# A change to a kernel

A Trainium2 kernel in raw Bass. Each change is traced through the code before it is run; then its result is given, and at the end why.

## The inputs

From the reference program:

~~~python
D_MODEL = 1024
BATCH = 1
SEQ = 256
DEPTH = 2
GRID_W = 64
CTX_LEN = 256
BRANCH_WIDTH = D_MODEL // 2
N_BRANCH = 3
HEAD_DIM = 64
NA_HEADS = BRANCH_WIDTH // HEAD_DIM
NA_KH_MAX = 8
NA_KW = 16
ROPE_THETA = 10000.0
NEG_INF = -1e30
POOL_WINDOWS = (2, 4, 8, 16)
POOL_GROUPS = len(POOL_WINDOWS)
POOL_GROUP_DIM = BRANCH_WIDTH // POOL_GROUPS
HY_ORDER = 2
HY_SHORT = 3
HY_EMB_DIM = 33
HY_FILTER_HIDDEN = 64
HY_MIN_DECAY = math.log(1e-2) / 0.3
HY_MAX_DECAY = math.log(1e-2) / 1.5
N_EXPERTS = 16
N_GROUPS = 4
EXPERTS_PER_GROUP = N_EXPERTS // N_GROUPS
TOP_K = 2
EXPERT_FF = D_MODEL // 2
N_MOD = 6
RMS_EPS = 1e-6
POOL_OFF = 3 * BRANCH_WIDTH
HY_OFF = POOL_OFF + BRANCH_WIDTH
GATE_OFF = HY_OFF + (HY_ORDER + 1) * BRANCH_WIDTH
IN_WIDTH = GATE_OFF + N_BRANCH * D_MODEL
kernel_name = 'hybrid_natten_pool_hyena_moe_dit'
~~~

The reference program's inputs, by name, type and shape:

~~~text
x: float32 [1, 256, 1024]
c: float32 [1, 1024]
ctx: float32 [1, 256, 1024]
c_ctx: float32 [1024]
norm1_g: float32 [2, 1024]
norm2_g: float32 [2, 1024]
w_mod: float32 [2, 1024, 6144]
b_mod: float32 [2, 6144]
w_in: float32 [2, 1024, 6656]
rpb: float32 [2, 8, 15, 31]
pool_w: float32 [2, 4, 128, 128]
pool_scale: float32 [2, 512]
hy_short_w: float32 [2, 3, 1536]
hy_short_b: float32 [2, 1536]
hy_w1: float32 [2, 33, 64]
hy_b1: float32 [2, 64]
hy_freq: float32 [2, 64]
hy_w2: float32 [2, 64, 64]
hy_b2: float32 [2, 64]
hy_w3: float32 [2, 64, 2048]
hy_skip: float32 [2, 2, 512]
w_branch: float32 [2, 3, 512, 1024]
w_out: float32 [2, 1024, 1024]
w_router: float32 [1024, 16]
router_bias: float32 [16]
w_gate_e: float32 [2, 16, 1024, 512]
w_up_e: float32 [2, 16, 1024, 512]
w_down_e: float32 [2, 16, 512, 1024]
final_g: float32 [1024]
~~~

## The kernel

This version passes the check below. Parts that the changes do not touch are left out, as marked.

~~~python
from contextlib import ExitStack
import concourse.bass as bass
from concourse import mybir
P = 128
D = 1024
DK = D // P
SEQ = 256
CTX = 256
NT = SEQ + CTX
DEPTH = 2
BW = D // 2
BK = BW // P
# ... lines 13 to 20 left out
MOD_T = N_MOD * DK
# ... lines 22 to 34 left out
RS = 3
RW = 2048
WS = 4
AHEAD = 2
MOD_C = 24
IN_C = 14
MERGE_C = 18
OUT_C = 4
# ... lines 43 to 47 left out
HALVES = 2 * (IN_C + 2 * MERGE_C // 3 + OUT_C)
C_G1, C_G2, C_BMOD = 0, 8, 16
C_PS = C_BMOD + MOD_T
C_TAP = C_PS + BK
# ... lines 52 to 54 left out
C_N = C_FILT + 3
IN_ORDER = [8, 9, 10, 11, 12, 13, 6, 7, 0, 1, 2, 3, 4, 5]
# ... lines 57 to 62 stand in the diff
TWO_PI = 6.283185307179586
def build(nc, a, out):
    ctx = ExitStack()
    with ctx:
        def sb(name, shape, dt=F32):
            return ctx.enter_context(nc.sbuf_tensor(name, shape, dt))
        def sem(name):
            return ctx.enter_context(nc.semaphore(name))
        def sems(name, n=DEPTH):
            return [sem(f"{name}{i}") for i in range(n)]
        def both(name):
            return [sem(name)] * DEPTH
        def tcols(l):
            return NT if l == 0 else SEQ
        def streams(l):
            return 2 if l == 0 else 1
# ... lines 79 to 83 left out
        ring_r = nc.alloc_sbuf_tensor_at("ring_parts", [P, RS, RW], F32R, offset=ring_at)
# ... lines 85 to 98 left out
        ident, perm, tri, ones = (square[:, i, :] for i in range(4))
# ... lines 100 to 120 left out
        def area(o, n):
            assert o + n <= MIX
            return mix[:, o:o + n]
        ys = area(0, 6144).rearrange("p (n c t) -> p n c t", n=3, c=BK)
        qT = ys[:, 0]
        ys_pool = ys[:, 1]
# ... lines 127 to 132 left out
        ys_hi = [mix_r[:, 10240:10240 + 12 * t].rearrange("p (n c t) -> p n c t", n=3, c=BK) for t in (NT, SEQ)]
        ys_lo = mix_r[:, 0:6144].rearrange("p (n c t) -> p n c t", n=3, c=BK)
        wb_hi = mix_r[:, 20480:22528]
        ctx_in, ctx_hi, ctx_lo = (v[:, :, SEQ:NT] for v in (xT, h_hi, h_lo))
        def in_context(l, at):
            return l == 1 and order[at][0] == "merge" and order[at][2] % 6 == 4
        mg_hi = [mix_r[:, 10240:10240 + 8 * t].rearrange("p (k t) -> p k t", k=DK) for t in (NT, SEQ)]
        mg_lo = mix_r[:, 0:4096].rearrange("p (k t) -> p k t", k=DK)
        merged = area(6144, 4096).rearrange("p (k t) -> p k t", k=DK)
# ... lines 142 to 148 stand in the diff
        def by_layer(name, n, rows=P):
            return [area(p[name], n)[0:rows] for p in places]
# ... lines 151 to 160 left out
        mrow = work[:, 3072:4096].rearrange("p (i c) -> p i c", i=2)
# ... lines 162 to 173 left out
        rtmp = area(16384, 512).rearrange("p (i t) -> p i t", i=2)
        rope = area(16896, 512).rearrange("p (i t) -> p i t", i=2)
# ... lines 176 to 181 left out
        gate_t = work[:, 0:1024].rearrange("p (i t) -> p i t", i=2)
# ... lines 183 to 191 left out
        share2 = area(5504, 16).rearrange("p (b x) -> p b x", x=2)
        share = area(5568, 8)
# ... lines 194 to 199 stand in the diff
        cnt_u, over_idx = counts[:, 0:1], counts[:, 1:2]
        wsel = sb("wsel", [P, 2, 4])
# ... lines 202 to 234 left out
        bank = [ctx.enter_context(nc.psum_tensor(f"bank{i}", [P, 512], F32)) for i in range(8)]
# ... lines 236 to 240 left out
        ring_used = sem("ring_used")
        w_h = sem("weight_half_leading")
        w_l = sem("weight_half_split")
        w_u = sem("weight_half_used")
# ... lines 245 to 253 left out
        m_ev = both("mod_rows_copied")
# ... lines 255 to 265 left out
        j_pe = sems("proj_products")
        j_c = both("conv_centre")
        j_d = sems("proj_taken_dve")
        j_a = both("proj_taken_act")
        pw_pe = both("pool_products")
        pw_a = both("pool_scaled")
# ... lines 272 to 292 left out
        g_yl = sem("branch_in_split")
        g_wc = sem("branch_weights_beside_ring")
        g_wh = sem("branch_weights_leading")
        g_wl = sem("branch_weights_split")
        g_pe = sems("merge_products")
        g_t = both("gate_tanh")
# ... lines 299 to 358 left out
        def mbank(i):
            return bank[5 + i % 2]
# ... lines 361 to 381 left out
        def merge_chunk(m):
            n, r = divmod(m, DK)
            return 6 * n + 3 * (r // 4) + 2 * (r % 4 // 2)
        order = [("mod", 0, k) for k in range(DK)]
        for l in range(DEPTH):
            order.append(("in", l, 0))
            for g in range(2 * IN_C - AHEAD):
                if g % 2 == 0:
# ... lines 390 to 405 stand in the diff
            n = (4, 8)[l]
            return i if s == 0 else n + (s - 1) * (n + n // 2) + i
# ... lines 408 to 411 left out
        def expert_chunk(l):
            pieces = {}
# ... lines 414 to 425 left out
        def full_at(idx):
            return 16 * (idx // RS + 1)
# ... lines 428 to 430 left out
        def _(sp):
# ... lines 432 to 449 left out
            def expert_load(l, c):
# ... lines 451 to 477 left out
                src = a[name][l, e].rearrange("(p k) n -> p (k n)", p=P)[:, h * 2048:(h + 1) * 2048]
                sp.dma_start(raw(l, c), src).then_inc(x_full[piece_sem(l, c)], 16)
            def filter_tables(l):
                if l == 0:
                    sp.dma_start(cc[:, 0, :], a["c_cols"]).then_inc(s_ldf[l], 16)
                    sp.dma_start(par[0][:], a["par0"]).then_inc(s_ldf[l], 16)
                for dst, src in ((fz[l], a["filter_in"]), (fw1[l], a["hy_w1"][l]), (fw2[l], a["hy_w2"][l])):
                    sp.dma_start(dst, src).then_inc(s_ldf[l], 16)
                if l == 0:
                    sp.dma_start(square[:], a["square"]).then_inc(s_ld, 16)
                    sp.dma_start(xT[:], a["x_cols"]).then_inc(s_ld, 16)
# ... lines 489 to 501 left out
            def mod_piece(p):
                if p:
                    sp.wait_ge(m_us, p)
                else:
# ... lines 506 to 513 stand in the diff
                for at in range(lo, before_experts[l]):
                    kind, ll, i = order[at]
                    if at == lo and l == 0:
                        filter_tables(l)
                    if at == lo + RS * (1 - l):
                        filter_transforms(l)
                    if at == at_of[("in", l, 1)]:
                        tables(l)
                    if kind == "mod":
                        k = 1
                        src = a["w_mod"][ll, i % DK * P:(i % DK + 1) * P, i // DK * RW:(i // DK + 1) * RW]
                        src = src.rearrange("p (k n) -> p k n", k=1)
                    else:
                        src, k = chunk_src(l, i + {"in": 0, "merge": IN_C, "out": IN_C + MERGE_C}[kind])
                    if kind == "merge" and in_context(l, at):
                        sp.wait_ge(ring_full[at % RS], full_at(at - RS))
                        if i < 6:
                            sp.wait_ge(n_x, 3 * DK)
                        else:
                            sp.wait_ge(ring_used, direct_to[at - 6])
                        for x in range(2):
                            sp.dma_start(ctx_in[:, 4 * x:4 * x + 4], src[:, :, x * SEQ:(x + 1) * SEQ]).then_inc(g_wc, 16)
                        sp.nop().then_inc(ring_full[at % RS], 16)
                        continue
                    slot_free(at)
                    sp.dma_start(rview(at % RS, k), src).then_inc(ring_full[at % RS], 16)
                    for p in mod_behind.get(at, []):
                        mod_piece(p)
                    if l and kind == "merge" and i in once_behind:
                        expert_load(l, once_behind.index(i))
                if l + 1 < DEPTH:
                    sp.wait_ge(g_pe[l], 6 * DK)
                    filter_tables(l + 1)
                for c in range(len(once) if l else 0, EXP_C):
                    expert_load(l, c)
                sp.wait_ge(q_ix[l], l + 1)
                most = sp.value_load(cnt_u[0:1, 0:1], min_val=0, max_val=NT)
                sp.wait_ge(x_hd[l], 16 * l + 1)
                with sp.If(most > CAP[l]):
                    X = CAP[0] // CAP[l]
                    with sp.Fori(0, tcols(l) // CAP[l] - 1) as r:
                        with sp.Fori(0, E_N // X) as q:
# ... lines 556 to 573 left out
        def _(pool):
            for l in range(DEPTH):
                T = tcols(l)
                nt = T // P
                def trail(q, slot, x, raw):
                    pool.wait_ge(w_h, q + 1)
# ... lines 580 to 591 stand in the diff
                        pool.wait_ge(y_z[l], 2 * streams(l) * BK)
# ... lines 593 to 601 stand in the diff
                for m in range(AHEAD, DK):
                    trail(q0 + m0 + 3 * DK + m, m % WS, m % 2, at_of[("out", l, m // 2)] % RS)
# ... lines 604 to 610 left out
                def gather(e, dst, done):
                    pool.indirect_dma_start(
                        out=dst, out_offset=None, in_=h_rows[l][0:tcols(l), :],
                        in_offset=bass.IndirectOffsetOnAxis(ap=e, axis=0)).then_inc(done, 16)
# ... lines 615 to 677 left out
            for k in range(GAINS):
                pool.wait_ge(z_x[DEPTH - 1], 16 * (DEPTH - 1) + 2 * (k + 1))
                pool.tensor_scalar(gained[:, k, :], xT[:, k, 0:SEQ], fin_g[:, k:k + 1], None, ALU.mult).then_inc(n_x, 1)
        @block.tensor
        def _(pe):
            mm = nc.tensor.matmul
# ... lines 684 to 688 left out
            def norm_sum_added(inst, cols):
                pe.wait_ge(n_ad, inst // 2 + 1)
                mm(norm_bank(inst)[:, 0:cols], ones, nrm[:, 1, 0:cols], start=True, stop=True).then_inc(n_mm, 1)
            def mm3(dst, stat, mov, start, stop):
                first = mm(dst, stat[0], mov[0], start=start, stop=False)
                mm(dst, stat[1], mov[0], start=False, stop=False)
                return first, mm(dst, stat[0], mov[1], start=False, stop=stop)
# ... lines 696 to 702 stand in the diff
                if i == 2 and k == 0:
                    pe.wait_ge(m_tk[l], 3 * l + 1)
                if l:
                    pe.wait_ge(s_lds, transforms_to(0) + 16 * (DK * i + k + 1))
                    w = mod_next
                else:
                    at = at_of[("mod", l, DK * i + k)]
                    pe.wait_ge(ring_full[at % RS], full_at(at))
                    w = ring[:, at % RS]
                for c in range(4):
                    last = mm(mbank(i)[32 * c:32 * c + 32, :], csil[:, k, :], w[:, c * 512:(c + 1) * 512],
                              start=k == 0, stop=k == DK - 1)
                last.then_inc(m_us if l else ring_used, 1)
            def filter_in(l, i):
                if i == 0:
                    pe.wait_ge(s_ldf[l], 16 * (8 if l else 5))
                    mm(bank[2][0:HY_H, 0:SEQ], fw1[l], fz[l], start=True, stop=True).then_inc(f_p[l], 1)
                else:
                    pe.wait_ge(f_a[l], 6 * l + 1)
                    mm(bank[3][0:HY_H, 0:SEQ], fw2[l], fhid[l][1], start=True, stop=True).then_inc(f_p[l], 1)
# ... lines 723 to 777 left out
            for l in range(DEPTH):
                T = tcols(l)
                S = streams(l)
                q0 = l * HALVES
                def w_part(slot, k):
                    return w_hi[:, slot, k, :], w_lo[:, slot, k, :]
                def h_part(k, c0, c1):
                    return h_hi[:, k, c0:c1], h_lo[:, k, c0:c1]
                if l:
                    for k in range(DK):
# ... lines 788 to 805 stand in the diff
                        first, last = mm3(bank[6 + j % 2][:, 0:256].rearrange("p (x n) -> p x n", x=2),
# ... lines 807 to 823 stand in the diff
                        pe.wait_ge(f_d[l], 10 * l + 10)
                    elif g >= 2:
# ... lines 826 to 828 left out
                    proj_tile(g)
                    if g == 1:
                        spectra_a(l, 1)
                    elif g == 2:
                        spectra_b(l, 1)
                    if l == 0 and g in MOD_AFTER:
                        i, k = divmod(2 * MOD_AFTER[g], DK)
                        for h in range(2):
                            mod(l, 1 + i, k + h)
# ... lines 838 to 844 stand in the diff
                       ).then_inc(pw_pe[l], 1)
                pe.wait_ge(pw_a[l], 4 * l + BK)
                n = 0
                for o in range(HY_O):
                    for s in range(S):
# ... lines 850 to 852 left out
                        for j in range(2):
# ... lines 854 to 866 stand in the diff
                                for f in range(2):
                                    last = mm(bank[4 + c // 2][:, c % 2 * SEQ + i * P:c % 2 * SEQ + (i + 1) * P],
# ... lines 869 to 878 stand in the diff
                        if u >= 2:
# ... lines 880 to 888 stand in the diff
                def scores(v):
# ... lines 890 to 894 left out
                    if s == 0:
                        for h, rows in enumerate(halves):
                            mm(b[h][:, 0:SEQ], qrot[rows, c, x * P:(x + 1) * P], krot[rows, c, :], start=True, stop=True)
                    for h, rows in enumerate(halves):
                        mm(b[h][:, SEQ:NT] if s == 0 else b[h][:, 0:SEQ], qT[rows, c, s * SEQ + x * P:s * SEQ + (x + 1) * P],
                           kT[rows, c, SEQ:NT], start=True, stop=True).then_inc(a_sc[l], 1)
# ... lines 901 to 923 left out
                for v in range(U + 1):
                    if v + 2 < U:
                        scores(v + 2)
                    if v < U:
# ... lines 928 to 975 stand in the diff
                    if m >= 2:
# ... lines 977 to 979 left out
                    for k in range(DK):
                        if m == 0:
                            pe.wait_ge(h_l, 2 * DK * l + DK + k + 1)
                        first, last = mm3(bank[m % 2][:, 0:T], w_part(m % WS, k), (mg_hi[l][:, k, 0:T], mg_lo[:, k, 0:T]),
                                          k == 0, k == DK - 1)
                        if k == 0 and m:
                            first.then_inc(w_u, 1)
# ... lines 987 to 993 stand in the diff
                norm_sum_added(2 * l + 1, T)
                nt = T // P
                pe.wait_ge(q_io[l], 32 * (l + 1))
                for k in range(DK):
# ... lines 998 to 1000 left out
                    last = mm(bank[7][0:E_N, 0:T], wrt[:, k, :], hTs[2 * l + 1][:, k, 0:T], start=k == 0, stop=k == DK - 1)
# ... lines 1002 to 1275 left out
        def _(act):
# ... lines 1277 to 1312 left out
            def lead_h(inst, k):
                act.wait_ge(n_h, inst * DK + k + 1)
                act.wait_ge(n_c[0], inst * DK + k + 1)
                A(h_hi[:, k, :], hTs[inst][:, k, :], ACT.Copy).then_inc(h_h, 1)
# ... lines 1317 to 1319 left out
            def mod_rows(l, i):
                if l:
# ... lines 1322 to 1328 stand in the diff
                    act.wait_ge(m_co[l], 3 * l + 1)
                A(mrow[:, i % 2, :], mbank(i)[:, :], ACT.Copy).then_inc(m_ev[l], 1)
# ... lines 1331 to 1333 left out
            def spectrum_a(l, o):
                act.wait_ge(f_p[l], 8 * l + 4 + 3 * o)
                A(spec[:, o, 0, :], bank[2][:, :], ACT.Copy)
                A(spec[:, o, 1, :], bank[3][:, :], ACT.Copy).then_inc(f_a[l], 1)
            def spectrum_b(l, o):
                act.wait_ge(f_p[l], 8 * l + 5 + 3 * o)
                A(spec[:, o, 2, :], bank[2][:, :], ACT.Copy).then_inc(act_c, 1)
                A(spec[:, o, 3, :], bank[3][:, :], ACT.Copy)
                act.wait_ge(act_c, 2 * l + o + 1)
                A(spec[0:1, o, 2, :], bank[4][0:1, :], ACT.Copy).then_inc(f_a[l], 1)
            act.wait_ge(s_ldf[0], 16 * 5)
            A(cc[:, 1, :], cc[:, 0, :], ACT.Exp, scale=-1.0).then_inc(s_c, 1)
# ... lines 1346 to 1355 left out
            for l in range(DEPTH):
                T = tcols(l)
# ... lines 1358 to 1360 left out
                def lead(q, slot, x, raw, full):
                    act.wait_ge(ring_full[raw], full)
                    if not isinstance(q, int) or q >= WS:
                        act.wait_ge(w_u, q - (WS - 1))
                    A(w_hi[:, slot], rview(raw, 8)[:, :, x * P:(x + 1) * P], ACT.Copy).then_inc(w_h, 1)
                def lead_in(q):
                    at = half_at(l, q)
                    lead(q0 + q, q % WS, q % 2, at % RS, full_at(at))
# ... lines 1369 to 1376 left out
                for g in range(12):
                    lead_in(g + AHEAD)
                    act.wait_ge(j_pe[l], g + 1)
# ... lines 1380 to 1382 left out
                    A(dst, bank[g % 2][:, 0:T], ACT.Identity, scale=pc[:, C_TAP + 12 + g:C_TAP + 13 + g],
                      bias=pc[:, C_SB + g:C_SB + g + 1]).then_inc(j_c[l], 1)
                    if g == 1:
                        spectrum_a(l, 1)
                    elif g == 2:
                        spectrum_b(l, 1)
                    if l == 0 and g in (7, 11):
                        mod_rows(l, g // 7 if g == 7 else 2)
                for g in range(12, 16):
                    lead_in(g + AHEAD)
                for c in range(BK):
                    act.wait_ge(pw_pe[l], 4 * l + c + 1)
                    A(ys_pool[:, c, 0:T], bank[c][:, 0:T], ACT.Copy, scale=pc[:, C_PS + c:C_PS + c + 1]
                      ).then_inc(pw_a[l], 1)
                done = [16]
                def take_tiles(n):
# ... lines 1399 to 1413 stand in the diff
                    done[0] += n
                for n in range(2 * S):
                    if n:
                        act.wait_ge(y_f[l], 16 * l + 4 * n)
# ... lines 1418 to 1424 stand in the diff
                    w = NT if units[v][2] == 0 else SEQ
                    for h in range(2):
# ... lines 1427 to 1440 left out
                def attended(v):
# ... lines 1442 to 1444 left out
                    A(qT[:, c, col:col + P], bank[6 + v % 2][:, 0:P], ACT.Copy).then_inc(a_o[l], 1)
# ... lines 1446 to 1460 left out
                def branch_in(n, h):
                    at = at_of[("merge", l, 6 * n + 3 * h + 1)]
                    if l and h:
                        act.wait_ge(g_wc, 32 * (n + 1))
                    else:
                        act.wait_ge(ring_full[at % RS], full_at(at))
                    if l == 0 and n + h:
                        act.wait_ge(g_pe[l], 2 * DK * n + 8 * h - 1)
                    elif l and n:
                        act.wait_ge(g_pe[l], 2 * DK * (n - 1) + 8 * h + 7)
                    if l and h:
                        A(ctx_hi, ctx_in, ACT.Copy).then_inc(g_wh, 1)
                    else:
                        A(wb_hi, ring[:, at % RS], ACT.Copy).then_inc(g_wh, 1)
# ... lines 1475 to 1478 left out
                for n in range(3):
                    for m in range(DK):
                        if l == 0 and m % 4 == 0:
                            branch_in(n, m // 4)
                        q = n * DK + m + AHEAD
                        if q < 3 * DK:
# ... lines 1485 to 1494 stand in the diff
                            branch_in(n + 1, 0)
                        if m and n == 2:
# ... lines 1497 to 1507 stand in the diff
                    if m >= 4:
                        norm_square(2 * l + 1, T, S, m - 4)
                    if l + 1 < DEPTH and m in (4, 6):
                        filter_sin(l + 1, m // 6)
                def split(c):
# ... lines 1513 to 1515 left out
                    A(xhi[c % XH], raw(0, c), ACT.Copy).then_inc(x_wh, 1)
# ... lines 1517 to 1608 left out
        def _(dve):
            V = nc.vector
            chain = [0]
            def link(ins, n=1):
                chain[0] += n
                ins.then_inc(dve_c, 1)
                dve.wait_ge(dve_c, chain[0])
# ... lines 1616 to 1738 left out
            for l in range(DEPTH):
                T = tcols(l)
# ... lines 1741 to 1840 left out
                for i, (src, dst) in enumerate(((qT, qrot), (kT, krot))):
# ... lines 1842 to 1848 stand in the diff
                units = units_of[l]
# ... lines 1850 to 1904 left out
                for n in range(3):
                    for m in range(DK):
                        if l == 0 and m % 4 == 0:
                            branch_in(n, m // 4)
                        dve.wait_ge(g_t[l], 3 * DK * l + n * DK + m + 1)
                        dve.wait_ge(g_pe[l], n * (2 * DK) + 2 * m + 2)
# ... lines 1911 to 1920 left out
                        elif l and m == 6 and n < 2:
                            branch_in(n + 1, 0)
                        if m and n == 2:
# ... lines 1924 to 1930 stand in the diff
                    inst = 2 * l + 1
# ... lines 1932 to 1940 left out
                for m in range(DK):
                    dve.wait_ge(o_pe[l], DK * l + m + 1)
                    for s in range(S):
# ... lines 1944 to 1950 stand in the diff
                    if m >= 3:
# ... lines 1952 to 2259 left out
    perm = np.zeros((P, P))
# ... lines 2261 to 2299 left out
def kernel(x, c, ctx, c_ctx, norm1_g, norm2_g, w_mod, b_mod, w_in, rpb, pool_w, pool_scale,
# ... lines 2301 to 2323 left out
    data["rpb_win"] = pad[:, :, 5 - r + slot, 63 + k - q].reshape(DEPTH, HEADS, P, 6, GRID)
    data["fin_g"] = cols(final_g)
    data["w_router"] = np.asarray(w_router).reshape(DK, P, E_N).transpose(1, 0, 2)
    data["router_bias"] = np.broadcast_to(np.asarray(router_bias), (P, E_N))
    for name, v in (("w_mod", w_mod), ("w_in", w_in), ("pool_w", pool_w), ("hy_w1", hy_w1), ("hy_w2", hy_w2),
# ... lines 2329 to 2335 stand in the diff
        arrays[f"in_{name}"] = v
        aps[name] = nc.dram_tensor(f"in_{name}", v.shape, mybir.dt.from_np(v.dtype), kind="ExternalInput").ap()
# ... lines 2338 to 2341 left out
~~~

## The check

Each version is built for the chip and then run in the instruction-level simulator with its race detector on. The run must end, and the outputs must be finite and agree with the reference within bounds. A version can fail by a data race, a semaphore race, a deadlock, NaN or inf, wrong values, a read of memory that it has not written, or a refusal by the build. The simulator fills memory that was never written with NaN and refuses most reads of bytes that still belong to an earlier tile.

## Change 1, to the kernel above

~~~diff
--- before.py
+++ after.py
@@ -57,6 +57,10 @@
 GATE_C0 = 14
 MOD_AFTER = {g: p for p, g in enumerate((1, 3, 4, 6, 7, 8, 10, 11))}
 MOD_COLS = {8: 1, 12: 2}
+PRE = [6, 3]
+TAKEN = 16 + PRE[0]
+SHORT, LONG = 0.36, 0.68
+ROOM = dict(start=(9.5, 11.0), rows=1.4, spectra=10.5, inverse=7.5)
 GAINS = 4
 POOL_PAD = 8
 POOL_L = SEQ + 2 * POOL_PAD
@@ -142,7 +146,7 @@
         hTs = [area(10240, 2048 if inst == 3 else 4096).rearrange("p (k t) -> p k t", k=DK) for inst in range(5)]
         cc = area(5376, 6 * DK).rearrange("p (i k) -> p i k", i=3)
         mod_next = area(16384, 2048)
-        mrow_next = area(19968, 512)
+        mrows_next = [area(o, 512) for o in (19968, 19968, 14336)]
         places = [dict(w3s=0, decay=2048, fz=3072, fw1=3328, fw2=3392, fhid=4096, fang=4864, fpm=6144, fraw=8192),
                   dict(w3s=4096, decay=6144, fz=14336, fw1=14592, fw2=14656, fang=14720, fhid=15232, fpm=12288,
                        fraw=18432, late_fpm=8192, late_fraw=0, late_fhid=22016)]
@@ -194,6 +198,8 @@
         pair = area(5584, 8).rearrange("p (i j x) -> p i j x", i=2, j=2)
         y_hi, y_lo = mix_r[:, 15360:16384], mix_r[:, 16384:17408]
         token_of, token_of_zeros = mix_r[:, 5888:6144], mix_r[:, 5888:6400]
+        ahead = sb("gates_ahead", [P, max(PRE[0] * NT, PRE[1] * SEQ)])
+        gates_ahead = [ahead[:, 0:PRE[l] * t].rearrange("p (m t) -> p m t", m=PRE[l]) for l, t in enumerate((NT, SEQ))]
         tidx = sb("tidx", [P, 64], U32)
         didx = sb("didx", [P, 2, 4], U32)
         counts = sb("counts", [P, 2], U32)
@@ -390,16 +396,35 @@
                     order.append(("in", l, (g + AHEAD) // 2))
                 if l == 0 and g in MOD_AFTER:
                     order += [("mod", l, DK + 2 * MOD_AFTER[g] + h) for h in range(2)]
-            order += [("merge", l, i) for i in range(MERGE_C)] + [("out", l, i) for i in range(OUT_C)]
+            first = sorted({merge_chunk(m) for m in range(PRE[l])})
+            order += [("merge", l, i) for i in first + [i for i in range(MERGE_C) if i not in first]]
+            order += [("out", l, i) for i in range(OUT_C)]
             assert len(order) == before_experts[l]
         assert len(order) == MOD_C + DEPTH * (IN_C + MERGE_C + OUT_C)
         at_of = {c: p for p, c in enumerate(order)}
         split_c = [kind in ("in", "out") or kind == "merge" and i % 3 != 1 for kind, _, i in order]
         def half_at(l, q):
-            return at_of[("in", l, q // 2)] if q < 2 * IN_C else at_of[("merge", l, 0)]
-        def fill(l, where):
-            k = 2 // streams(l)
-            return (k, 2 * k, k)[where]
+            return at_of[("in", l, q // 2)] if q < 2 * IN_C else at_of[("merge", l, merge_chunk(q - 2 * IN_C))]
+        def step_us(l, u):
+            return LONG if 4 <= u < 8 or l == 0 and not 8 <= u < 16 else SHORT
+        def fill_plan(l):
+            sizes = [step_us(l, u) for u in range(16 + PRE[l]) for _ in range(DK)]
+            rooms = [ROOM["start"][l]]
+            for n in range(2 * streams(l)):
+                rooms += [ROOM["rows"], ROOM["spectra"], ROOM["inverse"]]
+            plan, at = [], 0
+            for room in rooms:
+                n = 0
+                while at < len(sizes) and room > 0:
+                    room -= sizes[at]
+                    at, n = at + 1, n + 1
+                plan.append(n)
+            left = len(sizes) - at
+            return plan, [left * (u + 1) // 8 - left * u // 8 for u in range(8)]
+        def taken_by(l):
+            plan, swaps = fill_plan(l)
+            ends = [sum(plan[:3 * n + 1]) // DK for n in range(2 * streams(l) + 1)]
+            return [b - a for a, b in zip([0] + ends[1:], ends[1:])] + [16 + PRE[l] - ends[-1]]
         halves_to = [2 * sum(split_c[:i + 1]) for i in range(len(order))]
         direct_to = [i + 1 - sum(split_c[:i + 1]) for i in range(len(order))]
         def gate_up_chunk(l, s, i):
@@ -506,8 +531,10 @@
                     sp.wait_ge(a_o[0], len(units_of[0]))
                 i, k = divmod(p, DK)
                 sp.dma_start(mod_next, a["w_mod"][1, k * P:(k + 1) * P, i * RW:(i + 1) * RW]).then_inc(s_lds, 16)
-            mod_behind = {at_of[("merge", 0, 0)] + 6 * n + i: [8 * n + k for k in ks] for n in range(3)
-                          for i, ks in ((2, (0,)), (3, (1, 2, 3)), (5, (4,)), (6, (5, 6, 7)))}
+            base = at_of[("merge", 0, 0)]
+            mod_behind = {base + 5: [0], base + 6: [1, 2, 3], base + 8: [4], base + 9: [5, 6, 7], base + 11: [8],
+                          base + 12: [9, 10, 11], base + 14: [12], base + 15: [13, 14, 15], base + 17: [16],
+                          base + 18: [17, 18, 19], base + 19: [20, 21], base + 20: [22], base + 21: [23]}
             once_behind = (6, 9, 12)
             for l in range(DEPTH):
                 lo = before_experts[l - 1] if l else 0
@@ -580,12 +607,18 @@
                     pool.tensor_tensor(w_lo[:, slot], rview(raw, 8)[:, :, x * P:(x + 1) * P],
                                        w_hi[:, slot].bitcast(F32), ALU.subtract).then_inc(w_l, 1)
                 q0 = l * HALVES
-                for q in range(2 * IN_C + AHEAD):
+                def trail_ahead(q):
                     trail(q0 + q, q % WS, q % 2, half_at(l, q) % RS)
+                early = 2 * IN_C + AHEAD + max(0, sum(taken_by(l)[:-1]) - 16 - 1)
+                for q in range(early):
+                    trail_ahead(q)
                 pool.wait_ge(y_m[l], 8 * l + 4 * streams(l))
                 pool.dma_start(rope, a["rope"]).then_inc(r_ld[l], 16)
                 pool.dma_start(colmask, a["colmask"]).then_inc(r_ld[l], 16)
                 for c in range(BK):
+                    if c == 2:
+                        for q in range(early, 2 * IN_C + AHEAD + PRE[l]):
+                            trail_ahead(q)
                     if c >= 2:
                         pool.wait_ge(a_mx[l], 2 * ((c - 2) * 2 * streams(l) + 2))
                     else:
@@ -593,9 +626,12 @@
                     pool.dma_start(bias[:, c % 2], a["rpb_win"][l, 2 * c:2 * c + 2].rearrange("h p s j -> p h s j")
                                    ).then_inc(b_ld[l][c % 2], 16)
                 m0 = 2 * IN_C
-                with pool.Fori(0, 3) as n:
+                for m in range(PRE[l] + AHEAD, DK + AHEAD):
+                    trail_ahead(m0 + m)
+                with pool.Fori(0, 2) as n:
                     for m in range(AHEAD, DK + AHEAD):
-                        trail(n * DK + (q0 + m0 + m), m % WS, m % 2, (at_of[("merge", l, 0)] + merge_chunk(m)) % RS)
+                        trail(n * DK + (q0 + m0 + DK + m), m % WS, m % 2,
+                              (at_of[("merge", l, 6)] + merge_chunk(m)) % RS)
                 pool.wait_ge(h_l, 2 * DK * l + DK + 4)
                 pool.dma_start(wrt, a["w_router"]).then_inc(q_io[l], 16)
                 pool.dma_start(iota, a["iota"]).then_inc(q_io[l], 16)
@@ -696,7 +732,7 @@
             def mod_columns(l, i):
                 pe.wait_ge(m_ev[l], 3 * l + i + 1)
                 for x in range(4):
-                    rows = mrow_next if l else mrow[:, i % 2]
+                    rows = mrows_next[i] if l else mrow[:, i % 2]
                     last = tp(mbank(i)[:, x * P:(x + 1) * P], rows[:, x * P:(x + 1) * P], ident)
                 last.then_inc(m_co[l], 1)
             def mod(l, i, k):
@@ -788,18 +824,24 @@
                         norm_sum(2 * l, NT, k)
                     pe.wait_ge(z_x[l - 1], 16 * l)
                     filters(l, 1)
-                def proj_tile(g):
-                    cols = NT if g >= 20 else T
+                def proj_steps(g):
+                    cols = NT if 20 <= g < 24 else T
+                    q = g if g < 24 else g - 4
                     b = bank[g % 2 if g < 12 else g % 4 if g < 16 else 6 + g % 2]
-                    pe.wait_ge(w_l, q0 + g + 1)
+                    pe.wait_ge(w_l, q0 + q + 1)
                     for k in range(DK):
                         if g == 0:
                             pe.wait_ge(h_l, 2 * DK * l + k + 1)
-                        first, last = mm3(b[:, 0:cols], w_part(g % WS, k), h_part(k, 0, cols), k == 0, k == DK - 1)
+                        first, last = mm3(b[:, 0:cols], w_part(q % WS, k), h_part(k, 0, cols), k == 0, k == DK - 1)
                         if g and k == 0:
-                            first.then_inc(w_u, 1)
-                    last.then_inc(j_pe[l], 1)
-                def value_tile(i, j):
+                            first.then_inc(w_u, 2 if g == 32 else 1)
+                        if k == DK - 1:
+                            last.then_inc(j_pe[l], 1)
+                        yield
+                def proj_tile(g):
+                    for _ in proj_steps(g):
+                        pass
+                def value_steps(i, j):
                     pe.wait_ge(w_l, q0 + 24 + 2 * i + 2)
                     for k in range(DK):
                         w = [v[:, 2 * i:2 * i + 2, k, :] for v in (w_hi, w_lo)]
@@ -807,17 +849,19 @@
                                           h_part(k, j * P, (j + 1) * P), w, k == 0, k == DK - 1)
                         if j + k == 0:
                             first.then_inc(w_u, 2 if i else 1)
-                    last.then_inc(j_pe[l], 1)
-                done = [0]
-                def fill_tiles(n):
-                    for u in range(done[0], done[0] + n):
+                        if k == DK - 1:
+                            last.then_inc(j_pe[l], 1)
+                        yield
+                def all_fill_steps():
+                    for u in range(16 + PRE[l]):
                         if u >= 2:
-                            pe.wait_ge(j_a[l], 16 * l + u - 1)
-                        if u < 8:
-                            proj_tile(16 + u)
-                        else:
-                            value_tile((u - 8) // 4, u % 4)
-                    done[0] += n
+                            pe.wait_ge(j_a[l], TAKEN * l + u - 1)
+                        yield from value_steps((u - 8) // 4, u % 4) if 8 <= u < 16 else proj_steps(16 + u)
+                steps = all_fill_steps()
+                plan, swap_plan = fill_plan(l)
+                def fill_steps(n):
+                    for _ in range(n):
+                        next(steps)
                 for g in range(16):
                     if g in (14, 15):
                         pe.wait_ge(f_a[l], 6 * l + 6)
@@ -838,7 +882,7 @@
                     if l == 0 and g in MOD_COLS:
                         mod_columns(l, MOD_COLS[g])
                 pe.wait_ge(m_tk[l], 3 * l + 3)
-                fill_tiles(fill(l, 0))
+                fill_steps(plan[0])
                 for c in range(BK):
                     pe.wait_ge(j_d[l], 12 + c + 1)
                     mm(bank[c][:, 0:T], poolw[:, c, :], ypool[:, c, 0:T], start=True, stop=True
@@ -854,13 +898,12 @@
                             for c in range(BK):
                                 last = tp(bank[4 + j][:, c * P:(c + 1) * P], hy_f[:, j, c, :], ident)
                             last.then_inc(y_tp[l], 1)
-                        if n:
-                            fill_tiles(fill(l, 0))
+                        fill_steps(plan[3 * n + 1])
                         pe.wait_ge(y_zt[l], 8 * l + 2 * n + 2)
                         for f in (0, 2, 1, 3):
                             mm(bank[f][:], dft_z[:, f * P:(f + 1) * P], zt[:, f // 2, :], start=True, stop=True
                                ).then_inc(y_f[l], 1)
-                        fill_tiles(fill(l, 1))
+                        fill_steps(plan[3 * n + 2])
                         pe.wait_ge(y_m[l], 8 * l + 2 * n + 2)
                         for c in range(BK):
                             for i in range(2):
@@ -869,10 +912,8 @@
                                               hy_y[:, 2 * i + f, c * P:(c + 1) * P], dft_i[:, 2 * i + f, :],
                                               start=f == 0, stop=f == 1)
                             last.then_inc(y_i[l], 1)
-                        fill_tiles(fill(l, 2))
+                        fill_steps(plan[3 * n + 3])
                         n += 1
-                pe.wait_ge(j_pe[l], 32)
-                pe.nop().then_inc(w_u, 2)
                 for i, src in enumerate((qT, kT)):
                     for c in range(BK):
                         u = i * BK + c
@@ -880,9 +921,12 @@
                             pe.wait_ge(r_d[l], 8 * l + u - 1)
                         elif u == 0:
                             pe.wait_ge(y_z[l], 2 * S * BK)
-                            pe.wait_ge(j_a[l], 16 * l + 16)
-                        mm(bank[6 + u % 2][:, 0:SEQ], perm, src[:, c, 0:SEQ], start=True, stop=True
+                            pe.wait_ge(j_a[l], TAKEN * l + 8)
+                        mm(bank[2 + u % 2][:, 0:SEQ], perm, src[:, c, 0:SEQ], start=True, stop=True
                            ).then_inc(r_pe[l], 1)
+                        fill_steps(swap_plan[u])
+                pe.wait_ge(j_pe[l], 32 + PRE[l])
+                pe.nop().then_inc(w_u, 1)
                 pe.wait_ge(r_d[l], 8 * l + 8)
                 units = units_of[l]
                 U = len(units)
@@ -928,48 +972,64 @@
                         transposes(v)
                     if v:
                         values(v - 1)
+                def gate(n, m, done, carry=None):
+                    pe.wait_ge(w_l, n * DK + (q0 + 2 * IN_C + m + 1))
+                    for k in range(DK):
+                        first, last = mm3(bank[m % 2][:, 0:T], w_part(m % WS, k), h_part(k, 0, T), k == 0, k == DK - 1)
+                        if k == 0 and carry is not None:
+                            first.then_inc(carry, 1)
+                    last.then_inc(done, 1)
+                def branch(n, m, done, carry=None):
+                    h, r = divmod(m, 4)
+                    bslot = at_of[("merge", l, 6 * n + 3 * h + 1)] % RS
+                    if m == 0:
+                        pe.wait_ge(g_yl, n + (3 * l + 1))
+                    if r == 0:
+                        pe.wait_ge(g_wl, n * 2 + (6 * l + h + 1))
+                    for k in range(BK):
+                        if l and h:
+                            w = [v[:, r // 2 * 4 + k, r % 2 * P:(r % 2 + 1) * P] for v in (ctx_hi, ctx_lo)]
+                        else:
+                            w = [v.rearrange("p (k n) -> p k n", k=BK)[:, k, r * P:(r + 1) * P]
+                                 for v in (wb_hi, ring_r[:, bslot])]
+                        y = [v[:, n, k, 0:T] for v in (ys_hi[l], ys_lo)]
+                        first, last = mm3(bank[2 + m % 2][:, 0:T], w, y, k == 0, k == BK - 1)
+                        if k == 0 and carry is not None:
+                            first.then_inc(carry, 1)
+                    last.then_inc(g_pe[l], done)
+                pieces = [0]
+                def next_mod(n):
+                    for p in range(pieces[0], pieces[0] + n):
+                        mod(1, p // DK, p % DK)
+                    pieces[0] += n
                 pe.wait_ge(a_o[l], U)
                 for n in range(3):
                     for m in range(DK):
-                        h, r = divmod(m, 4)
-                        b_at = at_of[("merge", l, 3 * h + 1)]
-                        bslot = b_at % RS
-                        pe.wait_ge(w_l, n * DK + (q0 + 2 * IN_C + m + 1))
                         pe.wait_ge(g_d[l], n * DK + (m + 1))
-                        def gate(carry):
-                            for k in range(DK):
-                                first, last = mm3(bank[m % 2][:, 0:T], w_part(m % WS, k), h_part(k, 0, T),
-                                                  k == 0, k == DK - 1)
-                                if k == 0 and carry is not None:
-                                    first.then_inc(carry, 1)
-                            last.then_inc(g_pe[l], 1)
-                        def branch(carry):
-                            for k in range(BK):
-                                if l and h:
-                                    w = [v[:, r // 2 * 4 + k, r % 2 * P:(r % 2 + 1) * P] for v in (ctx_hi, ctx_lo)]
-                                else:
-                                    w = [v.rearrange("p (k n) -> p k n", k=BK)[:, k, r * P:(r + 1) * P]
-                                         for v in (wb_hi, ring_r[:, bslot])]
-                                y = [v[:, n, k, 0:T] for v in (ys_hi[l], ys_lo)]
-                                first, last = mm3(bank[2 + m % 2][:, 0:T], w, y, k == 0, k == BK - 1)
-                                if k == 0 and carry is not None:
-                                    first.then_inc(carry, 1)
-                            last.then_inc(g_pe[l], 1)
-                        if r < 3:
-                            gate(w_u if m == 4 else None)
-                            if m == 0:
-                                pe.wait_ge(g_yl, n + (3 * l + 1))
-                            if r == 0:
-                                pe.wait_ge(g_wl, n * 2 + (6 * l + h + 1))
-                            branch(w_u)
+                        if n == 0 and m < PRE[l]:
+                            if m == 4:
+                                gate(0, PRE[l], j_pe[l], ring_used)
+                                next_mod(1)
+                            branch(0, m, 2, w_u if m == 4 else None)
+                        elif n == 0 and l == 0:
+                            branch(0, m, 2)
+                            if m == DK - 1:
+                                next_mod(1)
+                                gate(0, m, j_pe[l], ring_used)
+                        elif m % 4 < 3:
+                            gate(n, m, g_pe[l], w_u if m == 4 else None)
+                            branch(n, m, 1, w_u)
                         else:
-                            branch(None)
-                            gate(ring_used)
-                        if l == 0:
-                            mod(1, n, m)
-                            if n and m == 2:
-                                mod_columns(1, n - 1)
-                    pe.wait_ge(g_pe[l], n * (2 * DK) + (2 * DK))
+                            branch(n, m, 1)
+                            gate(n, m, g_pe[l], ring_used)
+                        if l == 0 and (n or m in (3, 5)):
+                            next_mod(1)
+                        if l == 0 and n and m == 5:
+                            mod_columns(1, n - 1)
+                    if n == 0 and l == 0:
+                        pe.wait_ge(j_pe[l], 32 + DK)
+                    else:
+                        pe.wait_ge(g_pe[l], n * (2 * DK) + (2 * DK))
                     pe.nop().then_inc(w_u, 1)
                 for m in range(DK):
                     pe.wait_ge(w_l, q0 + 2 * IN_C + 3 * DK + m + 1)
@@ -987,7 +1047,9 @@
                     last.then_inc(o_pe[l], 1)
                     if l + 1 < DEPTH and m in (1, 4):
                         filter_in(l + 1, m // 4)
-                    if l == 0 and m == 2:
+                    if l == 0 and m < 4:
+                        next_mod(1)
+                    if l == 0 and m == 5:
                         mod_columns(1, 2)
                 pe.wait_ge(o_pe[l], DK * l + DK)
                 pe.nop().then_inc(w_u, 1)
@@ -1322,7 +1384,7 @@
                     act.wait_ge(m_us, DK * (i + 1))
                     if i:
                         act.wait_ge(m_co[l], 3 * l + i)
-                    A(mrow_next, mbank(i)[:, :], ACT.Copy).then_inc(m_ev[l], 1)
+                    A(mrows_next[i], mbank(i)[:, :], ACT.Copy).then_inc(m_ev[l], 1)
                     return
                 act.wait_ge(ring_used, direct_to[at_of[("mod", l, DK * i + DK - 1)]])
                 if i == 2:
@@ -1399,15 +1461,19 @@
                     for g in range(done[0], done[0] + n):
                         if g < 24:
                             lead_in(g + AHEAD)
-                        elif g % 4 == 0:
+                        elif g in (24, 28):
                             for x in range(2):
                                 lead_in(26 + (g - 24) // 2 + x)
+                        if g >= 32:
+                            lead_in(g - 4 + AHEAD)
                         act.wait_ge(j_pe[l], g + 1)
                         b = bank[6 + g % 2]
                         if g < 20:
                             A(qT[:, g - 16, 0:T], b[:, 0:T], ACT.Copy, scale=DH ** -0.5).then_inc(j_a[l], 1)
                         elif g < 24:
                             A(kT[:, g - 20, :], b[:, :], ACT.Copy).then_inc(j_a[l], 1)
+                        elif g >= 32:
+                            A(gates_ahead[l][:, g - 32, :], b[:, 0:T], ACT.Copy).then_inc(j_a[l], 1)
                         else:
                             h, j = divmod(g - 24, 4)
                             A(vtok[:, j, h * 256:(h + 1) * 256], b[:, 0:256], ACT.Copy).then_inc(j_a[l], 1)
@@ -1418,7 +1484,8 @@
                     for j in range(2):
                         act.wait_ge(y_tp[l], 8 * l + 2 * n + j + 1)
                         A(zt[:, j, :], bank[4 + j][:, :], ACT.Copy).then_inc(y_zt[l], 1)
-                    take_tiles(sum(fill(l, w) for w in range(3)))
+                    take_tiles(taken_by(l)[n])
+                take_tiles(taken_by(l)[-1])
                 units = units_of[l]
                 U = len(units)
                 def exps(v):
@@ -1485,10 +1552,16 @@
                             at = at_of[("merge", l, merge_chunk(q))]
                         else:
                             at = at_of[("out", l, (q - 3 * DK) // 2)]
-                        lead(q0 + 2 * IN_C + q, q % WS, q % 2, at % RS, full_at(at))
-                        act.wait_ge(g_pe[l], 2 * DK * n + 2 * m + (2 if m % 4 == 3 else 1))
+                        if n or m >= PRE[l]:
+                            lead(q0 + 2 * IN_C + q, q % WS, q % 2, at % RS, full_at(at))
+                        if n == 0 and l == 0:
+                            if m >= PRE[l]:
+                                act.wait_ge(j_pe[l], 32 + m + 1)
+                        elif n or m >= PRE[l]:
+                            act.wait_ge(g_pe[l], 2 * DK * n + 2 * m + (2 if m % 4 == 3 else 1))
                         act.wait_ge(g_d[l], n * DK + m + 1)
-                        A(gate_t[:, m % 2, 0:T], bank[m % 2][:, 0:T], ACT.Tanh, scale=0.5).then_inc(g_t[l], 1)
+                        gate_v = gates_ahead[l][:, m, :] if n == 0 and m < PRE[l] else bank[m % 2][:, 0:T]
+                        A(gate_t[:, m % 2, 0:T], gate_v, ACT.Tanh, scale=0.5).then_inc(g_t[l], 1)
                         if l and m == 2:
                             branch_in(n, 1)
                         elif l and m == 6 and n < 2:
@@ -1497,11 +1570,11 @@
                             lead_merged(m - 1)
                         if m == 1 and n < 2:
                             parts_in(n + 1)
-                        if l == 0 and n and m == 0:
+                        if l == 0 and n and m == 4:
                             mod_rows(1, n - 1)
                 lead_merged(DK - 1)
                 for m in range(AHEAD, DK):
-                    if l == 0 and m == AHEAD:
+                    if l == 0 and m == 6:
                         mod_rows(1, 2)
                     at = at_of[("out", l, m // 2)]
                     lead(q0 + 2 * IN_C + 3 * DK + m, m % WS, m % 2, at % RS, full_at(at))
@@ -1842,7 +1915,7 @@
                     for c in range(BK):
                         u = i * BK + c
                         dve.wait_ge(r_pe[l], 8 * l + u + 1)
-                        link(V.tensor_tensor(rtmp[:, 0, :], bank[6 + u % 2][:, 0:SEQ], rope[:, 1, :], ALU.mult))
+                        link(V.tensor_tensor(rtmp[:, 0, :], bank[2 + u % 2][:, 0:SEQ], rope[:, 1, :], ALU.mult))
                         link(V.tensor_tensor(rtmp[:, 1, :], src[:, c, 0:SEQ], rope[:, 0, :], ALU.mult))
                         V.tensor_tensor(dst[:, c, :], rtmp[:, 0, :], rtmp[:, 1, :], ALU.add).then_inc(r_d[l], 1)
                         dve.wait_ge(r_d[l], 8 * l + u + 1)
@@ -1924,7 +1997,7 @@
                             trail_merged(m - 1)
                         if m == 1 and n < 2:
                             parts_in(n + 1)
-                        if l == 0 and n and m == 3:
+                        if l == 0 and n and m == 6:
                             mod_take(1, n - 1)
                 trail_merged(DK - 1)
                 def squares_added(k):
@@ -1944,7 +2017,7 @@
                         v = xT[:, m, s * SEQ:(s + 1) * SEQ]
                         V.scalar_tensor_tensor(v, bank[m % 2][:, s * SEQ:(s + 1) * SEQ], half_gate[:, m, s:s + 1], v,
                                                ALU.mult, ALU.add).then_inc(o_d[l], 1)
-                    if l == 0 and m == 3:
+                    if l == 0 and m == 6:
                         mod_take(1, 2)
                     if l + 1 < DEPTH and m in (1, 4):
                         angle(l + 1, m // 4)
@@ -2329,7 +2402,7 @@
                     ("hy_w3", hy_w3), ("w_branch", w_branch), ("w_out", w_out), ("w_gate_e", w_gate_e),
                     ("w_up_e", w_up_e), ("w_down_e", w_down_e)):
         data[name] = v
-    nc = bacc.Bacc("TRN2", target_bir_lowering=False, num_devices=1)
+    nc = bacc.Bacc("TRN2", target_bir_lowering=False, num_devices=1, dynamic_dma_scratch_size=4096)
     arrays, aps = {}, {}
     for name, v in data.items():
         v = np.ascontiguousarray(v)
~~~

### Trace

1. The diff in order:
 - Constants: `PRE = [6, 3]`, `TAKEN = 22`, and the `ROOM` and step times.
 - `mrow_next` becomes three areas, the third at 14336.
 - A new SBUF tensor `ahead`, with views `gates_ahead`.
 - `order` puts the first gate chunks ahead; `half_at` follows it; `fill` becomes `fill_plan` and `taken_by`.
 - `mod_behind` is respread.
 - Pool: `trail_ahead`, `early`, and a `Fori` of two trips.
 - PE: projections and values become generators stepped by `fill_steps`; the rotation swaps move from banks 6/7 to 2/3; `j_a` is waited at `TAKEN*l + 8`; the gate and branch loop and the mod pieces are rewritten.
 - ACT: `take_tiles` gains g>=32; takes follow `taken_by`; tanh reads `gates_ahead`.
 - DVE reads banks 2/3 and moves `mod_take`.
 - The build gets `dynamic_dma_scratch_size=4096`.

2. Space. `ahead` holds max(6*512, 3*256) = 3072 fp32, or 12288 bytes per partition. The Trainium skill's SBUF page gives the DMA-descriptor scratch as 16 KiB per partition, so 4096 should free 12288, the same amount. The sum balances. Whether 4096 bytes serve every Pool DMA is not settled by the printed lines.

3. `w_u` count. Layer 0: proj g=1..23 gives 23, values give 1 and 2, g=32 gives 2, g=33..37 give 5, and the nop gives 1. The total is 34 = 28 + 6 halves. Layer 1: 23+3+2+2+1 = 31 = 28 + 3. Both agree with the halves consumed, so `lead`'s wait `q - (WS - 1)` stays in step.

4. Fill plan, layer 0. Steps cost 0.68 for u<8 and u>=16, and 0.36 for 8..15; there are 176 steps.
 - Start 9.5: 14 steps.
 - Pass 0: 3, 16, 12 (to 45). Pass 1: 3, 16, 21 (to 85).
 - Pass 2: 4, 30, 16 (to 135). Pass 3: 3, 16, 12 (to 166).
 - Ten steps remain for the swaps, 1,1,1,2,1,1,1,2.
 - `taken_by(0)` = 5, 5, 6, 4, 2, which sums to 22.

5. Can PE in layer 0 stall on a take that ACT cannot reach? Tile u waits `j_a >= TAKEN*l + u - 1` at step 8u. The start covers steps 0..13, tiles 0 and 1 only, with no wait. Tile 2 begins at step 16, inside pass 0's rows, after PE has issued the transposes that increment `y_tp`. ACT can then copy `zt` and take tile 0. In later passes ACT takes exactly the tiles complete by the end of the pass. Layer 0 moves.

6. The swap banks. Forward transforms use banks 0-3, while the inverse and the transposes use 4 and 5. The swaps wait `y_z` at `2 * S * BK`, and attention waits `r_d` at `8 * l + 8`. The wait on all sixteen takes is gone, so is `vtok` complete before `values`? ACT takes the last tiles before its first `exps`. The Trainium skill's PSUM page calls the ScalarE queue strict FIFO, so a PE wait on a later ACT result would cover it; the lines of `values` that carry such a wait are left out.

7. Fill plan, layer 1. `step_us(1, u)` is LONG only for 4<=u<8, so u=0..3 cost 0.36. The start room is `ROOM["start"][1]` = 11.0. After 30 steps 10.8 is spent and 0.2 remains above zero, so a 31st is taken. `plan[0]` is 31 steps: tiles 0, 1, 2 and seven steps of tile 3. The old `fill(1, 0)` was 2 tiles.

8. What does step 16 of that start wait for? The seventeenth `next(steps)` enters u=2 and runs `pe.wait_ge(j_a[l], TAKEN * l + u - 1)`, which is 22 + 2 - 1 = 23. `j_a` is `both`, one semaphore over the layers, and layer 0's 22 takes leave it at 22. Only a layer 1 take can raise it to 23.

9. When can ACT make that take? ACT's order in layer 1 is:
 - `for c in range(BK): act.wait_ge(pw_pe[l], 4 * l + c + 1)`, which needs 5 for c=0.
 - In pass n=0, `act.wait_ge(y_tp[l], 8 * l + 2 * n + j + 1)`, which needs 9.
 - Then `take_tiles(taken_by(l)[0])`.

 `pw_pe` rises in PE's `mm(bank[c][:, 0:T], poolw[:, c, :], ...)`, which follows `fill_steps(plan[0])` in program order. `pw_pe` is `both`, with 4 from layer 0, so 5 comes only from that matmul. `y_tp` rises later still on PE. Before the takes, ACT's loops over g<12 and 12..15 call only `lead_in`. Does anything else increment `j_a`? Every printed `j_a` increment is in `take_tiles`, and the earlier code's counts of 16 per layer match its 16 takes.

10. The cycle: PE waits for `j_a` = 23, ACT waits for `pw_pe` = 5, and PE would produce that only after its wait. A second wait is blocked too. Tile u=2 is g=18, which waits `w_l >= q0 + 19`. Half 18 is led by `lead_in(g + AHEAD)` with g=16 inside `take_tiles`, since the g<16 loops lead only through half 17. Pool's trail waits on `w_h` for it. Both waits stall on the same missing take, on every schedule.

11. Remaining places, briefly.
 - `order`'s prefix is [0,2,3] for layer 0 and [0,2] for layer 1. From chunk 6 on it is sequential, so Pool's `Fori` over two trips keeps a fixed ring residue (6 is divisible by `RS`).
 - `branch_in` at n=0, h=1 waits `g_pe >= 7`; branches add 2 each, so it passes after m=3.
 - The mod pieces: next_mod runs 1 at m=3, 1 in m=4, 1 at m=5, 1 at m=7, 16 in n=1,2 and 4 in the out loop, 24 in all. That matches `mod_behind`'s 24.

12. Weighing. Layer 0's counts close, and no fault in it is shown by the printed lines. The layer 1 start is sized 31 steps where only 16 can run before the first take, and no take can precede the pool products that follow it on PE. The forecast is a deadlock in layer 1, certain on every schedule; an unseen hazard in layer 0 is the only thing that could be met before it.

Verdict before the run: it deadlocks (chance of passing: 3 in 100).

### Result

The version deadlocked.

~~~text
DeadlockException: Deadlock detected!
simulate(): machine quiescent with 40 timeline(s) still parked — deadlock:
  core 0 I-10509: parked on SemWait { wait: SyncWait { sync_type: semaphore, id: 118, ant_name: Some("filter_dve"), wait_mode: sem_ge_imm, wait_value: Some(11), wait_reg: None }, receive_overhead_ns: 8 }
  core 0 I-12761: parked on SemWait { wait: SyncWait { sync_type: semaphore, id: 117, ant_name: Some("filter_pe"), wait_mode: sem_ge_imm, wait_value: Some(9), wait_reg: None }, receive_overhead_ns: 7 }
  core 0 I-239: parked on SemWait { wait: SyncWait { sync_type: semaphore, id: 116, ant_name: Some("mod_piece_used"), wait_mode: sem_ge_imm, wait_value: Some(22), wait_reg: None }, receive_overhead_ns: 0 }
[cut]
~~~

## Trying a fix

The printed message, which is cut, shows a layer 0 cycle. `mod_piece_used` 22 is SP's `mod_piece(22)`. Twenty pieces precede the output loop and m=0 uses one, so the count is 21. At m=1 PE enters `filter_in(1, 0)`, which waits `s_ldf`; SP issues `filter_tables(1)` only after pieces 22 and 23. Hence `filter_pe` lacks 9 and `filter_dve` 11. The four pieces moved into that loop set it off. `filter_in` must follow piece 22's use: m=3; swapping the calls at m=1 still leaves piece 23 blocked. Steps 8 to 10 hold for layer 1, so its start needs a cap of `2 * DK` steps. Also, `mrows_next[2]`, 14336 to 14848, covers `fw2` and part of `fang`; its copy must follow `filter_sin(1, 1)`.

~~~diff
--- before.py
+++ after.py
@@ -416,5 +416,5 @@
             for room in rooms:
                 n = 0
-                while at < len(sizes) and room > 0:
+                while at < len(sizes) and room > 0 and (plan or at < 2 * DK):
                     room -= sizes[at]
                     at, n = at + 1, n + 1
@@ -1046,5 +1046,5 @@
                             first.then_inc(w_u, 1)
                     last.then_inc(o_pe[l], 1)
-                    if l + 1 < DEPTH and m in (1, 4):
+                    if l + 1 < DEPTH and m in (3, 4):
                         filter_in(l + 1, m // 4)
                     if l == 0 and m < 4:
@@ -1575,5 +1575,5 @@
                 lead_merged(DK - 1)
                 for m in range(AHEAD, DK):
-                    if l == 0 and m == 6:
+                    if l == 0 and m == 7:
                         mod_rows(1, 2)
                     at = at_of[("out", l, m // 2)]
~~~

By m=3 piece 22 is used, so SP can issue piece 23 and the tables. DVE has released m=1 before its `angle` wait. Layer 1 starts with 16 steps; its passes end at steps 54 and 101, taking 6 and 6 tiles, and 7 remain. Step 96 has released the slot for half 29, so Pool can reach `rope`. PE's columns wait for ACT's m=7 copy without a cycle. Left-out expert areas and waits remain the main risk. Chance of passing: 66 in 100.

The patched version passed the check.

The run confirms that the deadlock is gone; the patched version was not run on a chip. `m in (3, 4)` cures the printed cycle by moving a consumer, without added waits. The cap and the move to m=7 were not tested alone, so no run shows that either is needed. The area from 14336 to 14848 also covers `fz` and `fw1`. That the m=6 copy harms `fang` rests on left-out `angle` lines, so the try's "must follow" is only likely. The cap moves 15 of layer 1's 31 early steps behind the pool products; by steps 8 to 10 they could not have run before them.

## Why change 1 failed

The rule comes from the code: SP and PE each issue in program order and block at a wait, so a load must not stand behind a wait that only work after its own consumer can satisfy. Before the change all 24 pieces were used in the merge loops, ahead of PE's output loop. A chip would hang too: the Trainium skill's page on debugging hangs names an unsatisfiable set of semaphore waits.

The trace in hindsight. The trace reached the outcome by a wrong cause. The run stopped in layer 0's output loop, before the layer 1 start that step 10 blames.

Step 12 is false where it says "no fault in it is shown by the printed lines": the layer 0 output loop shows one. Its forecast of a deadlock in layer 1, "certain on every schedule", is false as the stop met.

Step 11 counted 24 pieces correctly but did not order the last four against `filter_in`.

Step 9 is false where it says that ACT's loops before the takes "call only `lead_in`": the loop over g<12 also waits for `j_pe`, copies out of the banks and calls `spectrum_a`, `spectrum_b` and, in layer 0, `mod_rows`. None of these takes a tile, so the layer 1 cycle of steps 7 to 10 still recounts correctly from the printed lines. No run showed it: the first stop came earlier, and the patched version had the cap in place.

Steps 2 and 6 rested in part on left-out lines.

To carry over. When pieces of work move into a later loop, order each piece's load and use against every other wait of both queues there; matching totals do not show that the producer can still reach the load the consumer needs first.
